# A change to a kernel

A Trainium2 kernel in Tile for eight cores. Each change is traced through the code before it is run; then its result is given, and at the end why.

## The inputs

From the reference program:

~~~python
D_MODEL = 1024
BATCH = 1
SEQ = 512
DEPTH = 1
N_META = 16
BLOCK_Q = 128
DIFF_HEADS = 8
DIFF_HEAD_DIM = 64
DIFF_V_DIM = 2 * DIFF_HEAD_DIM
DIFF_QK = DIFF_HEADS * 2 * DIFF_HEAD_DIM
DIFF_WIDTH = DIFF_HEADS * DIFF_V_DIM
SB_HEADS = 16
SB_HEAD_DIM = 64
SB_WIDTH = SB_HEADS * SB_HEAD_DIM
IN_SIZES = [DIFF_QK, DIFF_QK, DIFF_WIDTH, DIFF_WIDTH,
            SB_WIDTH, SB_WIDTH, SB_WIDTH, SB_WIDTH,
            D_MODEL, D_MODEL]
IN_OFFSETS = [int(v) for v in np.cumsum(IN_SIZES)[:-1]]
N_IN = int(sum(IN_SIZES))
DN_ALPHA = (2.0 * DEPTH) ** 0.25
DN_BETA = (8.0 * DEPTH) ** -0.25
LN_EPS = 1e-5
RMS_EPS = 1e-5
kernel_name = 'hybrid_diffattn_stickbreaking_gated_merge'
_drawn_inputs = setup_float32
def setup_float32(seed: int = 0) -> dict:
    key = jax.random.key(0)
    ks = jax.random.split(key, 14)
    f32 = jnp.float32
    x = jax.random.normal(ks[0], (BATCH, SEQ, D_MODEL), f32)
    meta_tokens = jax.random.normal(ks[1], (N_META, D_MODEL), f32)
    emb_ln_g = 1.0 + 0.02 * jax.random.normal(ks[2], (D_MODEL,), f32)
    emb_ln_b = 0.02 * jax.random.normal(ks[3], (D_MODEL,), f32)
    col_scale = np.concatenate([np.full((n,), DN_BETA if i in (2, 6) else 1.0, np.float32)
                                for i, n in enumerate(IN_SIZES)])
    w_in = jax.random.normal(ks[4], (DEPTH, D_MODEL, N_IN), f32) * (D_MODEL ** -0.5) * jnp.asarray(col_scale)
    b_gate = 0.01 * jax.random.normal(ks[5], (DEPTH, 2, D_MODEL), f32)
    diff_lambda = 0.1 * jax.random.normal(ks[6], (DEPTH, 4, DIFF_HEAD_DIM), f32)
    diff_subln_g = 1.0 + 0.02 * jax.random.normal(ks[7], (DEPTH, DIFF_V_DIM), f32)
    w_br_diff = jax.random.normal(ks[8], (DEPTH, DIFF_WIDTH, D_MODEL), f32) * (DIFF_WIDTH ** -0.5) * DN_BETA
    w_br_sb = jax.random.normal(ks[9], (DEPTH, SB_WIDTH, D_MODEL), f32) * (SB_WIDTH ** -0.5) * DN_BETA
    w_out = jax.random.normal(ks[10], (DEPTH, D_MODEL, D_MODEL), f32) * (D_MODEL ** -0.5) * DN_BETA
    ln_g = 1.0 + 0.02 * jax.random.normal(ks[11], (DEPTH, D_MODEL), f32)
    ln_b = 0.02 * jax.random.normal(ks[12], (DEPTH, D_MODEL), f32)
    return {'x': x, 'meta_tokens': meta_tokens, 'emb_ln_g': emb_ln_g, 'emb_ln_b': emb_ln_b,
            'w_in': w_in, 'b_gate': b_gate, 'diff_lambda': diff_lambda, 'diff_subln_g': diff_subln_g,
            'w_br_diff': w_br_diff, 'w_br_sb': w_br_sb, 'w_out': w_out, 'ln_g': ln_g, 'ln_b': ln_b}
def setup_float32(seed=0):
    import zlib
    import numpy as np
    out = dict(_drawn_inputs(seed))
    spreads = {}
    factors = {'meta_tokens': 4.293,
     'emb_ln_g': 2.765,
     'emb_ln_b': 2.734,
     'b_gate': 34.679,
     'diff_lambda': 5.519,
     'diff_subln_g': 34.807,
     'ln_g': 7.984,
     'ln_b': 8.168}
    for name, (base, spread) in spreads.items():
        noise = np.random.default_rng([zlib.crc32(name.encode()), seed]).standard_normal(out[name].shape)
        drawn = base * np.exp(spread * noise) if base else spread * noise
        out[name] = __import__('jax').numpy.asarray(drawn.astype(out[name].dtype))
    for name, factor in factors.items():
        out[name] = (out[name] * factor).astype(out[name].dtype)
    return out
def setup_inputs():
    return {k: jnp.asarray(v).astype(jnp.bfloat16) for k, v in setup_float32(0).items()}
~~~

## The kernel

This version passes the check below. Lines that stand in the diff are not repeated here, as marked.

~~~python
import numpy as np
import ml_dtypes
from concourse import mybir, bass
AF = mybir.ActivationFunctionType
ALU = mybir.AluOpType
bf = mybir.dt.bfloat16
f32 = mybir.dt.float32
f32r = mybir.dt.float32r
EPS = 1e-5
ALPHA = 2.0 ** 0.25
NEG = -1e30
GROUPS = [list(range(8))]
Q0 = [max(0, 128 * j - 16) for j in range(5)]
NC = [512 - q for q in Q0]
OFF = [0, 512, 912, 1184, 1328]
def input_shard_spec():
    return {}
def _consts():
    p = np.arange(128)
    ident = np.eye(128, dtype=np.float32)
# ... lines 21 to 30 stand in the diff
def kernel(tc, ins, outs):
    nc = tc.nc
    out = outs[0]
    x = ins["x"]
    pid = nc.partition_id()
    blob_h, fold_h, alibi_h = _consts()
    blob_d = nc.inline_tensor(blob_h, name="cblob")
    fold_d = nc.inline_tensor(fold_h, name="cfold")
# ... lines 39 to 97 stand in the diff
            rowg[nm] = sb.tile([128, 512], bf, name="r" + nm)
# ... lines 99 to 222 stand in the diff
                for jj in range(j + 1, 5):
                    d = Q0[jj] - Q0[j]
                    nc.tensor.matmul(zcols(j, h, d, d + NC[jj]), lhsT=negones[:], rhs=spt[:, h, OFF[jj]:OFF[jj] + NC[jj]],
# ... lines 226 to 234 stand in the diff
        lps = sb.tile([128, 2], f32, name="lps")
        nc.vector.reduce_sum(lps[:], lpp[:], axis=mybir.AxisListType.X)
        lpe = sb.tile([128, 2], f32, name="lpe")
        nc.scalar.activation(lpe[:], lps[:], AF.Exp)
# ... lines 239 to 301 stand in the diff
                nc.scalar.activation(Pc[:, 0:L], E[:, 0:L], AF.Exp, bias=nm[:], scale=-1.0, accum_out=ss[:])
                r = sm.tile([128, 1], f32, name="r")
                nc.vector.reciprocal(r[:], ss[:])
                d = wk.tile([128, 128], bf, name=f"dg{c}")
                if c == 0:
                    nc.vector.tensor_scalar(d[:], ident, r[:], None, op0=ALU.mult)
                else:
# ... lines 309 to 403 stand in the diff
~~~

## The check

Each version is built for the chip and then run in the instruction-level simulator with its race detector on. The run must end, and the outputs must be finite and agree with the reference within bounds. A version can fail by a data race, a semaphore race, a deadlock, NaN or inf, wrong values, a read of memory that it has not written, or a refusal by the build. The simulator fills memory that was never written with NaN and refuses most reads of bytes that still belong to an earlier tile. Tile gives a tile its slot at its first write; tiles of one tag take their slots in the order in which the code first writes them, while other ready work may be reordered; a deadlock over slots is found when the kernel is built.

## Change 1, to the kernel above

~~~diff
--- before.py
+++ after.py
@@ -21,10 +21,11 @@
     negtri = -(p[:, None] >= p[None, :]).astype(np.float32)
     c = np.arange(144)
     mask = np.where(p[:, None] < c[None, :], 0.0, NEG).astype(np.float32)
-    blob = np.concatenate([ident, negtri, mask], axis=1).astype(ml_dtypes.bfloat16)
+    grp = 0.125 * (p[:, None] // 8 == p[None, :] // 8).astype(np.float32)
+    blob = np.concatenate([ident, negtri, mask, grp], axis=1).astype(ml_dtypes.bfloat16)
     same = (p[:, None] % 64 == p[None, :] % 64).astype(np.float32)
     sign = np.where(p < 64, 0.5, -0.5).astype(np.float32)
-    fold = np.concatenate([0.5 * same, same * sign[:, None]], axis=1).astype(np.float32)
+    fold = np.concatenate([0.5 * same, same * sign[:, None], ident], axis=1).astype(np.float32)
     slopes = 2.0 ** (-8.0 * np.arange(1, 9) / 8)
     alibi = (slopes[:, None] * np.arange(528)[None, :]).astype(np.float32)
     return blob, fold, alibi
@@ -39,59 +40,64 @@
     alibi_d = nc.inline_tensor(alibi_h, name="calibi")
     import contextlib
     es = contextlib.ExitStack()
+    ET = mybir.EngineType
     with es:
-        es.enter_context(nc.allow_non_contiguous_dma(reason="small parameter vectors"))
+        es.enter_context(nc.allow_non_contiguous_dma(reason="column blocks"))
         sb = es.enter_context(tc.sbuf_pool(name="sb", bufs=1))
         wk = es.enter_context(tc.sbuf_pool(name="wk", bufs=2))
-        sm = es.enter_context(tc.sbuf_pool(name="sm", bufs=4))
-        big = es.enter_context(tc.psum_pool(name="big", bufs=3))
-        pp = es.enter_context(tc.psum_pool(name="pp", bufs=2))
-        def bigt():
-            return big.tile([128, 1024], f32, name="big")
+        sm = es.enter_context(tc.sbuf_pool(name="sm", bufs=6))
+        pp = es.enter_context(tc.psum_pool(name="pp", bufs=8))
         def pt():
             return pp.tile([128, 512], f32, name="p")
-        xt = []
-        for j in range(5):
-            t = sb.tile([128, 1024], bf, name=f"x{j}")
-            if j == 0:
-                nc.sync.dma_start(out=t[0:16, :], in_=ins["meta_tokens"][:, :])
-                nc.sync.dma_start(out=t[16:128, :], in_=x[0, 0:112, :])
-            elif j < 4:
-                nc.sync.dma_start(out=t[:, :], in_=x[0, 128 * j - 16:128 * j + 112, :])
-            else:
-                nc.sync.dma_start(out=t[0:16, :], in_=x[0, 496:512, :])
-            xt.append(t)
-        blob = sb.tile([128, 400], bf, name="blob")
+        def ptb():
+            return pp.tile([128, 1024], bf, name="p")
+        xt = [sb.tile([128, 1024], bf, name=f"x{j}") for j in range(4)]
+        x4 = sb.tile([128, 128], bf, name="x4")
+        blob = sb.tile([128, 528], bf, name="blob")
+        rows = sb.tile([19, 128], bf, name="rows")
+        nc.sync.dma_start(out=xt[0][0:16, :], in_=ins["meta_tokens"][:, :])
+        nc.sync.dma_start(out=xt[0][16:128, :], in_=x[0, 0:112, :])
+        nc.scalar.dma_start(out=xt[1][:, :], in_=x[0, 112:240, :])
+        nc.sync.dma_start(out=xt[2][:, :], in_=x[0, 240:368, :])
+        nc.scalar.dma_start(out=xt[3][:, :], in_=x[0, 368:496, :])
+        nc.sync.dma_start(out=x4[:], in_=x[0, 496:512, :].rearrange("r (k p) -> (r k) p", p=128))
         nc.scalar.dma_start(out=blob[:], in_=blob_d[:, :])
+        nc.scalar.dma_start(out=rows[0:8, :], in_=ins["emb_ln_g"].rearrange("(k p) -> k p", p=128))
         ident = blob[:, 0:128]
         maskneg = blob[:, 256:400]
-        gcol = sb.tile([128, 8], bf, name="gcol")
-        nc.scalar.dma_start(out=gcol[:], in_=ins["emb_ln_g"].rearrange("(k p) -> p k", p=128))
-        bcol = sb.tile([128, 8], bf, name="bcol")
-        nc.scalar.dma_start(out=bcol[:], in_=ins["emb_ln_b"].rearrange("(k p) -> p k", p=128))
         wv_ = ins["w_in"][0].rearrange("(k p) (b c) -> p k b c", p=128, b=10)
         wblk = {}
-        def load_w(b, eng):
+        def load_w(b):
             t = sb.tile([128, 8, 128], bf, name=f"w{b}")
-            eng.dma_start(out=t[:], in_=wv_[:, :, b, bass.ds(pid * 128, 128)])
+            nc.sync.dma_start(out=t[:], in_=wv_[:, :, b, bass.ds(pid * 128, 128)])
             wblk[b] = t
-        load_w(4, nc.sync)
-        load_w(5, nc.sync)
+        load_w(4)
+        nc.sync.dma_start(out=rows[8:16, :], in_=ins["emb_ln_b"].rearrange("(k p) -> k p", p=128))
+        nc.sync.dma_start(out=rows[16:17, :], in_=ins["diff_subln_g"][:, :])
+        nc.sync.dma_start(out=rows[17:19, :], in_=ins["b_gate"][0, :, bass.ds(pid * 128, 128)])
+        load_w(5)
+        load_w(0)
+        load_w(1)
         wvt = sb.tile([128, 8, 2, 128], bf, name="wvt")
         nc.sync.dma_start(out=wvt[:, :, 1, :], in_=wv_[:, :, 6, bass.ds(pid * 128, 128)])
         nc.sync.dma_start(out=wvt[:, :, 0, :], in_=wv_[:, :, 2, bass.ds(pid * 128, 128)])
-        for b in (0, 1, 8, 9, 7, 3):
-            load_w(b, nc.sync)
         Bt = sb.tile([128, 528], f32, name="Bt")
-        nc.scalar.dma_start(out=Bt[:], in_=alibi_d[bass.ds(pid, 1), :].to_broadcast([128, 528]))
-        fold = sb.tile([128, 256], f32, name="fold")
-        nc.scalar.dma_start(out=fold[:], in_=fold_d[:, :])
+        nc.sync.dma_start(out=Bt[:], in_=alibi_d[bass.ds(pid, 1), :].to_broadcast([128, 528]))
         lp = sb.tile([128, 4, 64], bf, name="lp")
-        nc.scalar.dma_start(out=lp[:], in_=ins["diff_lambda"][0:1].to_broadcast([128, 4, 64]))
-        sgc = sb.tile([128, 1], bf, name="sgc")
-        nc.scalar.dma_start(out=sgc[:], in_=ins["diff_subln_g"].rearrange("a p -> p a"))
-        bgc = sb.tile([128, 2], bf, name="bgc")
-        nc.scalar.dma_start(out=bgc[:], in_=ins["b_gate"][0].rearrange("t (b p) -> p t b", p=128)[:, :, bass.ds(pid, 1)])
+        nc.sync.dma_start(out=lp[:], in_=ins["diff_lambda"][0:1].to_broadcast([128, 4, 64]))
+        for b in (7, 3, 8, 9):
+            load_w(b)
+        wtail = {}
+        for nm in ("w_br_sb", "w_br_diff", "w_out"):
+            t = sb.tile([128, 8, 1024], bf, name="t" + nm)
+            wtail[nm] = t
+        def load_tail(nm):
+            src = ins[nm][0].rearrange("(k p) c -> p k c", p=128)
+            for hh in range(2):
+                nc.sync.dma_start(out=wtail[nm][:, 4 * hh:4 * hh + 4, :], in_=src[:, 4 * hh:4 * hh + 4, :])
+        load_tail("w_br_sb")
+        fold = sb.tile([128, 384], f32, name="fold")
+        nc.sync.dma_start(out=fold[:], in_=fold_d[:, :])
         xr = sb.tile([128, 512], bf, name="xr")
         rowg = {}
         for nm in ("emb_ln_g", "emb_ln_b", "ln_g", "ln_b"):
@@ -99,124 +105,174 @@
         for h in range(2):
             hs = slice(64 * h, 64 * h + 64)
             cs = slice(512 * h, 512 * h + 512)
-            nc.scalar.dma_start(out=xr[hs, :], in_=x[0, bass.ds(pid * 64, 64), cs])
+            nc.sync.dma_start(out=xr[hs, :], in_=x[0, bass.ds(pid * 64, 64), cs])
             for nm in rowg:
                 v = ins[nm] if len(ins[nm].shape) == 1 else ins[nm][0]
-                nc.scalar.dma_start(out=rowg[nm][hs, :], in_=v[cs].partition_broadcast(64))
-        wtail = {}
-        for nm in ("w_br_sb", "w_br_diff", "w_out"):
-            t = sb.tile([128, 8, 1024], bf, name="t" + nm)
-            wtail[nm] = t
-            src = ins[nm][0].rearrange("(k p) c -> p k c", p=128)
-            for hh in range(2):
-                nc.sync.dma_start(out=t[:, 4 * hh:4 * hh + 4, :], in_=src[:, 4 * hh:4 * hh + 4, :])
+                nc.sync.dma_start(out=rowg[nm][hs, :], in_=v[cs].partition_broadcast(64))
+        load_tail("w_br_diff")
+        load_tail("w_out")
+        hT = sb.tile([128, 8, 528], bf, name="hT")
+        mhalf = sb.tile([128, 1], f32, name="mhalf")
+        m1 = sb.tile([128, 128], f32, name="m1")
+        grp = sb.tile([128, 128], f32, name="grp")
         negtri = sb.tile([128, 128], f32r, name="negtri")
-        nc.gpsimd.tensor_copy(negtri[:], blob[:, 128:256])
-        m1 = sb.tile([128, 128], f32, name="m1")
-        nc.gpsimd.memset(m1[:], -1.0)
         negones = sb.tile([128, 128], f32r, name="negones")
-        nc.gpsimd.tensor_copy(negones[:], m1[:])
-        mhalf = sb.tile([128, 1], f32, name="mhalf")
-        nc.gpsimd.memset(mhalf[:], -0.5)
-        nc.gpsimd.affine_select(out=Bt[:, 384:528], in_=Bt[:, 384:528], pattern=[[-1, 144]],
-                                compare_op=ALU.is_ge, fill=NEG, base=16, channel_multiplier=1)
-        def rsqrt_pool(dst, src, n):
+        def rsqrt_pool(dst, src, n=128, neg=False):
             e = sm.tile([128, 1], f32, name="rsq")
-            nc.gpsimd.tensor_scalar(e[:n], src, EPS, 1.0, op0=ALU.add, op1=ALU.mult)
+            nc.gpsimd.tensor_scalar(e[:n], src, -1.0 if neg else 1.0, EPS, op0=ALU.mult, op1=ALU.add)
             nc.gpsimd.tensor_tensor(dst, e[:n], mhalf[:n], op=ALU.pow)
-        hT = sb.tile([128, 8, 528], bf, name="hT")
-        tpA = big.tile([128, 4, 512], bf, name="big")
-        tpB = big.tile([128, 4, 512], bf, name="big")
-        tpC = big.tile([128, 8, 16], bf, name="big")
-        for j in range(5):
-            n = 128 if j < 4 else 16
-            st = sm.tile([128, 2, 6], f32, name="st")
-            nc.vector.bn_stats(st[:n, 0, :], xt[j][:n, 0:512])
-            nc.vector.bn_stats(st[:n, 1, :], xt[j][:n, 512:1024])
-            mv = sm.tile([128, 2], f32, name="mv")
-            nc.vector.bn_aggr(mv[:n], st[:n].rearrange("p a b -> p (a b)"))
-            rs = sm.tile([128, 1], f32, name="rs")
-            rsqrt_pool(rs[:n], mv[:n, 1:2], n)
-            xh = wk.tile([128, 1024], bf, name="xh")
-            nc.vector.tensor_scalar(xh[:n], xt[j][:n, :], mv[:n, 0:1], rs[:n], op0=ALU.subtract, op1=ALU.mult)
+        warm = sb.tile([128, 512], bf, name="warm")
+        nc.vector.memset(warm[:], 0.0)
+        with tc.manual_schedule(engines={ET.DVE, ET.Activation, ET.Pool, ET.PE}):
+            nc.gpsimd.memset(mhalf[:], -0.5)
+            nc.gpsimd.memset(m1[:], -1.0)
+            nc.gpsimd.tensor_copy(negones[:], m1[:])
+            wp = pt()
+            for i in range(8):
+                nc.tensor.matmul(wp[:], lhsT=warm[:, 0:128], rhs=warm[:], start=True, stop=True)
+            mean, rstd = {}, {}
+            junk = sb.tile([128, 1024], bf, name="junk")
+            def stats_dve(j):
+                st = sm.tile([128, 2, 6], f32, name="st")
+                nc.vector.bn_stats(st[:, 0, :], xt[j][:, 0:512])
+                nc.vector.bn_stats(st[:, 1, :], xt[j][:, 512:1024])
+                mv = sm.tile([128, 2], f32, name="mv")
+                nc.vector.bn_aggr(mv[:], st[:].rearrange("p a b -> p (a b)"))
+                mean[j] = mv[:, 0:1]
+                rstd[j] = sm.tile([128, 1], f32, name="rs")
+                rsqrt_pool(rstd[j][:], mv[:, 1:2])
+            asum = {}
+            def stats_act(j):
+                asum[j] = sm.tile([128, 2], f32, name="as")
+                nc.scalar.activation(junk[:], xt[j][:], AF.Identity, scale=1.0 / 1024, accum_out=asum[j][:, 0:1])
+                nc.scalar.activation(junk[:], xt[j][:], AF.Square, scale=1.0 / 32, accum_out=asum[j][:, 1:2])
+            def stats_fin(j):
+                m2 = asum[j]
+                nv = sm.tile([128, 1], f32, name="nv")
+                nc.vector.scalar_tensor_tensor(nv[:], m2[:, 0:1], m2[:, 0:1], m2[:, 1:2], op0=ALU.mult, op1=ALU.subtract)
+                mean[j] = m2[:, 0:1]
+                rstd[j] = sm.tile([128, 1], f32, name="rs")
+                rsqrt_pool(rstd[j][:], nv[:], neg=True)
+            xh = {}
+            def apply(j):
+                xh[j] = sb.tile([128, 1024], bf, name=f"xh{j}")
+                nc.vector.tensor_scalar(xh[j][:], xt[j][:], mean[j], rstd[j][:], op0=ALU.subtract, op1=ALU.mult)
+            tp = {}
+            def transp(j):
+                g = j // 2
+                if g not in tp:
+                    tp[g] = (ptb(), ptb())
+                for k in range(8):
+                    o = 256 * (k % 4) + 128 * (j % 2)
+                    nc.tensor.transpose(tp[g][k // 4][:, o:o + 128], xh[j][:, 128 * k:128 * k + 128], ident)
+            def evac(g, k, act):
+                src = tp[g][k // 4][:, 256 * (k % 4):256 * (k % 4) + 256]
+                dst = hT[:, k, 256 * g:256 * g + 256]
+                if act:
+                    nc.scalar.activation(dst, src, AF.Identity, bias=cols[:, 8 + k:9 + k], scale=cols[:, k:k + 1])
+                else:
+                    nc.vector.tensor_scalar(dst, src, cols[:, k:k + 1], cols[:, 8 + k:9 + k], op0=ALU.mult, op1=ALU.add)
+            stats_dve(0)
+            stats_act(1)
+            stats_dve(2)
+            nc.gpsimd.tensor_copy(grp[:], blob[:, 400:528])
+            stats_fin(1)
+            apply(0)
+            transp(0)
+            st4 = sm.tile([128, 6], f32, name="st4")
+            nc.vector.bn_stats(st4[:], x4[:])
+            mv4 = sm.tile([128, 2], f32, name="mv4")
+            nc.vector.bn_aggr(mv4[:], st4[:])
+            nc.vector.scalar_tensor_tensor(mv4[:, 1:2], mv4[:, 0:1], mv4[:, 0:1], mv4[:, 1:2], op0=ALU.mult, op1=ALU.add)
+            ps4 = pt()
+            nc.tensor.matmul(ps4[:, 0:2], lhsT=grp[:], rhs=mv4[:], start=True, stop=True)
+            rowp = ptb()
+            nc.tensor.transpose(rowp[:, 0:19], rows[:, :], ident[:19, :19])
+            apply(1)
+            cols = sb.tile([128, 19], f32, name="cols")
+            nc.vector.tensor_copy(cols[:], rowp[:, 0:19])
+            transp(1)
+            stats_act(3)
+            m4 = sm.tile([128, 2], f32, name="m4")
+            nc.vector.tensor_copy(m4[:], ps4[:, 0:2])
+            nv4 = sm.tile([128, 1], f32, name="nv4")
+            nc.vector.scalar_tensor_tensor(nv4[:], m4[:, 0:1], m4[:, 0:1], m4[:, 1:2], op0=ALU.mult, op1=ALU.subtract)
+            rs4 = sm.tile([128, 1], f32, name="rs4")
+            rsqrt_pool(rs4[:], nv4[:], neg=True)
+            apply(2)
+            transp(2)
+            stats_fin(3)
+            for k in (0, 2):
+                evac(0, k, False)
+                evac(0, k + 1, True)
+            xh4 = sb.tile([128, 128], bf, name="xh4")
+            nc.vector.tensor_scalar(xh4[:], x4[:], m4[:, 0:1], rs4[:], op0=ALU.subtract, op1=ALU.mult)
+            tp4 = ptb()
+            nc.tensor.transpose(tp4[:, 0:128], xh4[:], ident)
+            apply(3)
+            transp(3)
+            for k in (4, 6):
+                evac(0, k, False)
+                evac(0, k + 1, True)
+            t4 = sb.tile([128, 16, 8], f32, name="t4")
+            nc.vector.tensor_tensor(t4[:], tp4[:, 0:128].rearrange("p (r k) -> p r k", k=8), cols[:, 0:8].unsqueeze(1).to_broadcast([128, 16, 8]), op=ALU.mult)
+            nc.vector.tensor_tensor(hT[:, :, 512:528].rearrange("p k r -> p r k"), t4[:], cols[:, 8:16].unsqueeze(1).to_broadcast([128, 16, 8]), op=ALU.add)
+            nc.gpsimd.tensor_copy(negtri[:], blob[:, 128:256])
             for k in range(8):
-                if j < 4:
-                    dst = (tpA if k < 4 else tpB)[:, k % 4, 128 * j:128 * j + 128]
-                else:
-                    dst = tpC[:, k, :]
-                nc.tensor.transpose(dst, xh[:n, 128 * k:128 * k + 128], ident[:n, :n])
-        gcf = sb.tile([128, 8], f32, name="gcf")
-        nc.vector.tensor_copy(gcf[:], gcol[:])
-        bcf = sb.tile([128, 8], f32, name="bcf")
-        nc.vector.tensor_copy(bcf[:], bcol[:])
-        for k in range(8):
-            src = (tpA if k < 4 else tpB)[:, k % 4, :]
-            if k % 2 == 0:
-                nc.scalar.activation(hT[:, k, 0:512], src, AF.Identity, bias=bcf[:, k:k + 1], scale=gcf[:, k:k + 1])
-            else:
-                nc.vector.tensor_scalar(hT[:, k, 0:512], src, gcf[:, k:k + 1], bcf[:, k:k + 1], op0=ALU.mult, op1=ALU.add)
-        for k in range(8):
-            nc.vector.tensor_scalar(hT[:, k, 512:528], tpC[:, k, :], gcf[:, k:k + 1], bcf[:, k:k + 1], op0=ALU.mult, op1=ALU.add)
-        def projT(w, c0, c1, dst_ps):
-            for k in range(8):
-                nc.tensor.matmul(dst_ps, lhsT=w[:, k, :], rhs=hT[:, k, c0:c1], start=(k == 0), stop=(k == 7))
-        def q_proj(b, name):
-            p = pt()
-            projT(wblk[b], 16, 528, p[:])
-            t = sb.tile([128, 512], bf, name=name)
-            nc.scalar.activation(t[:], p[:], AF.Copy, scale=0.125)
-            return t
-        def k_proj(b, name, pad):
-            p = pt()
-            projT(wblk[b], 0, 512, p[:])
-            t = sb.tile([128, 640], bf, name=name)
-            if pad:
-                nc.vector.memset(t[:, 528:640], 0.0)
-            nc.vector.tensor_copy(t[:, 0:512], p[:])
-            p2 = pt()
-            projT(wblk[b], 512, 528, p2[:, 0:16])
-            nc.vector.tensor_copy(t[:, 512:528], p2[:, 0:16])
-            return t
-        qs = q_proj(4, "qs")
-        ks = k_proj(5, "ks", True)
-        zt = [bigt() for _ in range(3)]
+                evac(1, k, k % 2 == 1)
+            def projT(w, pieces, dst_ps):
+                for (c0, c1, d) in pieces:
+                    for k in range(8):
+                        nc.tensor.matmul(dst_ps[:, d:d + c1 - c0], lhsT=w[:, k, :], rhs=hT[:, k, c0:c1], start=(k == 0), stop=(k == 7))
+            QA, QB, QF = (16, 256, 0), (256, 528, 240), (16, 528, 0)
+            KA, KB, KF, KC = (0, 256, 0), (256, 512, 256), (0, 512, 0), (512, 528, 0)
+            pq, pk, pk2 = pt(), pt(), pt()
+            projT(wblk[4], [QA], pq)
+            projT(wblk[5], [KA], pk)
+            projT(wblk[4], [QB], pq)
+            projT(wblk[5], [KB], pk)
+            projT(wblk[5], [KC], pk2)
+        qs = sb.tile([128, 512], f32r, name="qs")
+        ks = sb.tile([128, 640], f32r, name="ks")
+        nc.gpsimd.memset(m1[:, 0:112], 0.0)
+        nc.gpsimd.tensor_copy(ks[:, 528:640], m1[:, 0:112])
+        nc.scalar.activation(qs[:], pq[:], AF.Copy, scale=0.125)
+        nc.vector.tensor_copy(ks[:, 0:512], pk[:])
+        nc.vector.tensor_copy(ks[:, 512:528], pk2[:, 0:16])
+        zt = [[pt() for _ in range(2)] for _ in range(3)]
         def zcols(j, h, c0=0, c1=None):
             c1 = NC[j] if c1 is None else c1
-            t = zt[min(j, 2)]
-            base = 512 * h + (OFF[j] - OFF[2] if j >= 2 else 0)
-            return t[:, base + c0:base + c1]
-        for j in range(5):
+            base = OFF[j] - OFF[2] if j >= 2 else 0
+            return zt[min(j, 2)][h][:, base + c0:base + c1]
+        for js in ((2, 3, 4), (1,), (0,)):
+            for j in js:
+                for h in range(2):
+                    hs = slice(64 * h, 64 * h + 64)
+                    nc.tensor.matmul(zcols(j, h), lhsT=ks[hs, 128 * j:128 * j + 128], rhs=qs[hs, Q0[j]:512],
+                                     start=(j <= 2), stop=False, skip_group_check=True)
+            for j in js:
+                for h in range(2):
+                    if j == 0:
+                        nc.tensor.matmul(zcols(0, h, 0, 128), lhsT=ident, rhs=maskneg[:, 16:144], start=False, stop=False, skip_group_check=True)
+                    else:
+                        n = min(144, NC[j])
+                        nc.tensor.matmul(zcols(j, h, 0, n), lhsT=ident, rhs=maskneg[:, 0:n], start=False, stop=False, skip_group_check=True)
+        spt = sb.tile([128, 2, 1344], f32r, name="spt")
+        SO, SN = [0, 512, 912], [512, 400, 432]
+        for i in (2, 1, 0):
             for h in range(2):
-                hs = slice(64 * h, 64 * h + 64)
-                nc.tensor.matmul(zcols(j, h), lhsT=ks[hs, 128 * j:128 * j + 128], rhs=qs[hs, Q0[j]:512],
-                                 start=(j <= 2), stop=False, skip_group_check=True)
-        for j in range(5):
-            for h in range(2):
-                if j == 0:
-                    nc.tensor.matmul(zcols(0, h, 0, 128), lhsT=ident, rhs=maskneg[:, 16:144], start=False, stop=False, skip_group_check=True)
-                else:
-                    n = min(144, NC[j])
-                    nc.tensor.matmul(zcols(j, h, 0, n), lhsT=ident, rhs=maskneg[:, 0:n], start=False, stop=False, skip_group_check=True)
-        spt = sb.tile([128, 2, 1344], f32r, name="spt")
-        def z3(i):
-            n = [512, 400, 432][i]
-            return zt[i][:].rearrange("p (h c) -> p h c", h=2)[:, :, 0:n]
-        def s3(t, i):
-            n = [512, 400, 432][i]
-            o = [0, 512, 912][i]
-            return t[:, :, o:o + n]
-        for i in (2, 1, 0):
-            nc.scalar.activation(s3(spt, i), z3(i), AF.Softplus)
-        vd = sb.tile([128, 5, 128], bf, name="vd")
-        vs = sb.tile([128, 5, 128], bf, name="vs")
-        for j in range(5):
-            n = 128 if j < 4 else 16
-            p = pt()
-            for k in range(8):
-                nc.tensor.matmul(p[:n, 0:256], lhsT=hT[:, k, 128 * j:128 * j + n], rhs=wvt[:, k, :, :].rearrange("p a b -> p (a b)"),
-                                 start=(k == 0), stop=(k == 7))
-            nc.vector.tensor_copy(vd[:n, j, :], p[:n, 0:128])
-            nc.vector.tensor_copy(vs[:n, j, :], p[:n, 128:256])
+                nc.scalar.activation(spt[:, h, SO[i]:SO[i] + SN[i]], zt[i][h][:, 0:SN[i]], AF.Softplus)
+        qd = sb.tile([128, 512], f32r, name="qd")
+        kd = sb.tile([128, 528], f32r, name="kd")
+        pq = pt()
+        projT(wblk[0], [QF], pq)
+        nc.vector.tensor_scalar(qd[:], pq[:], 0.125, None, op0=ALU.mult)
+        pk = pt()
+        projT(wblk[1], [KF], pk)
+        nc.vector.tensor_copy(kd[:, 0:512], pk[:])
+        pk2 = pt()
+        projT(wblk[1], [KC], pk2)
+        nc.vector.tensor_copy(kd[:, 512:528], pk2[:, 0:16])
         for j in (4, 3, 2, 1, 0):
             for h in range(2):
                 nc.tensor.matmul(zcols(j, h), lhsT=negtri[:], rhs=spt[:, h, OFF[j]:OFF[j] + NC[j]], start=False, stop=(j == 4), skip_group_check=True)
@@ -226,9 +282,19 @@
                                      start=False, stop=(jj == 4), skip_group_check=True)
         aT = sb.tile([128, 2, 1344], bf, name="aT")
         for i in (2, 1, 0):
-            nc.scalar.activation(s3(aT, i), z3(i), AF.Exp)
-        qd = q_proj(0, "qd")
-        kd = k_proj(1, "kd", False)
+            for h in range(2):
+                nc.scalar.activation(aT[:, h, SO[i]:SO[i] + SN[i]], zt[i][h][:, 0:SN[i]], AF.Exp)
+        vt = sb.tile([128, 5, 256], bf, name="vt")
+        vd, vs = vt[:, :, 0:128], vt[:, :, 128:256]
+        for j in range(5):
+            n = 128 if j < 4 else 16
+            p = pt()
+            for k in range(8):
+                nc.tensor.matmul(p[:n, 0:256], lhsT=hT[:, k, 128 * j:128 * j + n], rhs=wvt[:, k, :, :].rearrange("p a b -> p (a b)"),
+                                 start=(k == 0), stop=(k == 7))
+            nc.vector.tensor_copy(vt[:n, j, :], p[:n, 0:256])
+        nc.gpsimd.affine_select(out=Bt[:, 384:528], in_=Bt[:, 384:528], pattern=[[-1, 144]],
+                                compare_op=ALU.is_ge, fill=NEG, base=16, channel_multiplier=1)
         lpp = sb.tile([128, 2, 64], f32, name="lpp")
         nc.vector.tensor_tensor(lpp[:, 0, :], lp[:, 0, :], lp[:, 1, :], op=ALU.mult)
         nc.vector.tensor_tensor(lpp[:, 1, :], lp[:, 2, :], lp[:, 3, :], op=ALU.mult)
@@ -239,63 +305,38 @@
         nlam = sb.tile([128, 1], f32, name="nlam")
         nc.vector.tensor_tensor(nlam[:], lpe[:, 1:2], lpe[:, 0:1], op=ALU.subtract)
         nc.vector.tensor_scalar(nlam[:], nlam[:], -0.2, None, op0=ALU.add)
-        def tanh_of(b, name, bias=None):
-            p = pt()
-            projT(wblk[b], 16, 528, p[:])
-            th = wk.tile([128, 512], f32, name="th")
-            if bias is None:
-                nc.scalar.activation(th[:], p[:], AF.Tanh, scale=0.5)
-            else:
-                nc.scalar.activation(th[:], p[:], AF.Tanh, bias=bias, scale=0.5)
-            return p, th
-        def silu2(b, name):
-            p, th = tanh_of(b, name)
-            t = sb.tile([128, 512], bf, name=name)
-            nc.vector.scalar_tensor_tensor(t[:], th[:], 1.0, p[:], op0=ALU.add, op1=ALU.mult)
-            return t
-        g2s = silu2(7, "g2s")
-        yp = pt()
-        for j in range(5):
-            n = 128 if j < 4 else 16
-            for h in range(2):
-                nc.tensor.matmul(yp[64 * h:64 * h + 64, Q0[j]:512], lhsT=vs[:n, j, 64 * h:64 * h + 64],
-                                 rhs=aT[:n, h, OFF[j]:OFF[j] + NC[j]], start=(j == 0), stop=(j == 4), skip_group_check=True)
-        YsT = sb.tile([128, 512], bf, name="YsT")
-        nc.vector.scalar_tensor_tensor(YsT[:], yp[:], 0.5, g2s[:], op0=ALU.mult, op1=ALU.mult)
-        def a2a(src, name):
-            dst = sb.tile([128, 8, 64], bf, name=name)
-            with tc.collective(replica_groups=GROUPS, shared_outs=[dst[:]], sems=1) as cc:
-                inc = cc.remote_dma_broadcast_einops(dst[:], src[:].rearrange("p (s f) -> p s f", s=8), remote_sem=cc.sems[0], rearrange="R p S f -> S p R f")
-                cc.wait_inc(cc.sems[0], inc, acquire=[dst[:]])
-            return dst
-        YsA = a2a(YsT, "YsA")
-        g2d0 = silu2(3, "g2d0")
-        sg4 = sb.tile([128, 1], f32, name="sg4")
-        nc.vector.tensor_scalar(sg4[:], sgc[:], 0.4, None, op0=ALU.mult)
-        g2d = sb.tile([128, 512], bf, name="g2d")
-        nc.vector.tensor_scalar(g2d[:], g2d0[:], sg4[:], None, op0=ALU.mult)
-        YdT = sb.tile([128, 512], bf, name="YdT")
-        for i in range(4):
+        ex = {nm: sb.tile([128, 8, 64], bf, name="x" + nm) for nm in ("ys", "md", "ms", "yd")}
+        oa = sb.tile([128, 8, 512], bf, name="oa")
+        cc = es.enter_context(tc.collective(replica_groups=GROUPS, shared_outs=[t[:] for t in ex.values()] + [oa[:]], sems=5))
+        sem = dict(zip(list(ex) + ["oa"], cc.sems))
+        inc = {}
+        def send(nm, src):
+            inc[nm] = cc.remote_dma_broadcast_einops(ex[nm][:], src[:].rearrange("p (s f) -> p s f", s=8), remote_sem=sem[nm], rearrange="R p S f -> S p R f")
+        def recv(nm):
+            cc.wait_inc(sem[nm], inc[nm], acquire=[ex[nm][:]])
+        E = {}
+        def scores(i):
             L = 144 + 128 * i
             qsl = slice(128 * i, 128 * i + 128)
-            S = []
-            if L <= 512:
-                t = bigt()
+            lo = max(0, L - 512)
+            S = [pt(), pt()]
+            if lo:
+                S0 = pt()
                 for c in range(2):
-                    S.append(t[:, 512 * c:512 * c + L])
-                    nc.tensor.matmul(S[c], lhsT=qd[64 * c:64 * c + 64, qsl], rhs=kd[64 * c:64 * c + 64, 0:L], start=True, stop=True)
-            else:
-                tt = [bigt(), bigt()]
-                for c in range(2):
-                    S.append(tt[c][:, 496:1024])
-                    nc.tensor.matmul(tt[c][:, 496:512], lhsT=qd[64 * c:64 * c + 64, qsl], rhs=kd[64 * c:64 * c + 64, 0:16], start=True, stop=True)
-                for c in range(2):
-                    nc.tensor.matmul(tt[c][:, 512:1024], lhsT=qd[64 * c:64 * c + 64, qsl], rhs=kd[64 * c:64 * c + 64, 16:528], start=True, stop=True)
+                    nc.tensor.matmul(S0[:, 16 * c:16 * c + 16], lhsT=qd[64 * c:64 * c + 64, qsl], rhs=kd[64 * c:64 * c + 64, 0:lo], start=True, stop=True)
+            for c in range(2):
+                nc.tensor.matmul(S[c][:, 0:L - lo], lhsT=qd[64 * c:64 * c + 64, qsl], rhs=kd[64 * c:64 * c + 64, lo:L], start=True, stop=True)
             P, dg = [], []
             for c in range(2):
                 E = wk.tile([128, 528], f32, name=f"E{c}")
                 nm = sm.tile([128, 1], f32, name="nm")
-                nc.vector.tensor_tensor_reduce(out=E[:, 0:L], in0=S[c], in1=Bt[:, 528 - L:528], scale=-1.0, scalar=3.0e38,
+                init = 3.0e38
+                if lo:
+                    nm0 = sm.tile([128, 1], f32, name="nm0")
+                    nc.vector.tensor_tensor_reduce(out=E[:, 0:lo], in0=S0[:, 16 * c:16 * c + 16], in1=Bt[:, 528 - L:528 - L + lo], scale=-1.0, scalar=init,
+                                                   op0=ALU.add, op1=ALU.min, accum_out=nm0[:])
+                    init = nm0[:]
+                nc.vector.tensor_tensor_reduce(out=E[:, lo:L], in0=S[c][:, 0:L - lo], in1=Bt[:, 528 - L + lo:528], scale=-1.0, scalar=init,
                                                op0=ALU.add, op1=ALU.min, accum_out=nm[:])
                 Pc = wk.tile([128, 528], bf, name=f"P{c}")
                 ss = sm.tile([128, 1], f32, name="ss")
@@ -309,95 +350,139 @@
                     nc.vector.tensor_scalar(d[:], ident, r[:], nlam[:], op0=ALU.mult, op1=ALU.mult)
                 P.append(Pc)
                 dg.append(d)
-            at = bigt()
+            return P, dg
+        YdT = sb.tile([128, 512], bf, name="YdT")
+        def softmax_out(i, P, dg, g2d):
+            qsl = slice(128 * i, 128 * i + 128)
+            nt = i + 2
             AT = wk.tile([128, 640], bf, name="AT")
-            nt = i + 2
-            for j in range(nt):
-                n = 128 if j < nt - 1 else 16
-                for c in range(2):
-                    nc.tensor.matmul(at[:n, 128 * j:128 * j + 128], lhsT=P[c][:, 128 * j:128 * j + n], rhs=dg[c][:],
-                                     start=(c == 0), stop=(c == 1))
-            w = 128 * (nt - 1)
-            nc.vector.tensor_copy(AT[:, 0:w], at[:, 0:w])
-            nc.scalar.copy(AT[:16, w:w + 128], at[:16, w:w + 128])
+            at = pt()
             y = pt()
             for j in range(nt):
                 n = 128 if j < nt - 1 else 16
+                o = at[:n, 128 * j:128 * j + 128] if j < nt - 1 else y[:n, 128:256]
+                for c in range(2):
+                    nc.tensor.matmul(o, lhsT=P[c][:, 128 * j:128 * j + n], rhs=dg[c][:], start=(c == 0), stop=(c == 1))
+            w = 128 * (nt - 1)
+            nc.vector.tensor_copy(AT[:, 0:w], at[:, 0:w])
+            nc.scalar.copy(AT[:16, w:w + 128], y[:16, 128:256])
+            for j in range(nt):
+                n = 128 if j < nt - 1 else 16
                 nc.tensor.matmul(y[:, 0:128], lhsT=AT[:n, 128 * j:128 * j + 128], rhs=vd[:n, j, :], start=(j == 0), stop=(j == nt - 1))
-            junk = wk.tile([128, 128], bf, name="junk")
+            jk = wk.tile([128, 128], bf, name="jk")
             ssq = sm.tile([128, 1], f32, name="ssq")
-            nc.scalar.activation(junk[:], y[:, 0:128], AF.Square, scale=128.0 ** -0.5, accum_out=ssq[:])
+            nc.scalar.activation(jk[:], y[:, 0:128], AF.Square, scale=128.0 ** -0.5, accum_out=ssq[:])
             rr = sm.tile([128, 1], f32, name="rr")
-            rsqrt_pool(rr[:], ssq[:], 128)
+            rsqrt_pool(rr[:], ssq[:])
             yn = wk.tile([128, 128], bf, name="yn")
             nc.vector.tensor_scalar(yn[:], y[:, 0:128], rr[:], None, op0=ALU.mult)
-            yt = pp.tile([128, 128], bf, name="p")
-            nc.tensor.transpose(yt[:], yn[:], ident)
-            nc.vector.tensor_tensor(YdT[:, qsl], yt[:], g2d[:, qsl], op=ALU.mult)
-        YdA = a2a(YdT, "YdA")
+            yt = ptb()
+            nc.tensor.transpose(yt[:, 0:128], yn[:], ident)
+            nc.vector.tensor_tensor(YdT[:, qsl], yt[:, 0:128], g2d[:, qsl], op=ALU.mult)
+        def tanh_of(b, bias=None):
+            p = pt()
+            projT(wblk[b], [QF], p)
+            th = wk.tile([128, 512], f32, name="th")
+            if bias is None:
+                nc.scalar.activation(th[:], p[:], AF.Tanh, scale=0.5)
+            else:
+                nc.scalar.activation(th[:], p[:], AF.Tanh, bias=bias, scale=0.5)
+            return p, th
+        def silu2(b, name):
+            p, th = tanh_of(b)
+            t = sb.tile([128, 512], bf, name=name)
+            nc.vector.scalar_tensor_tensor(t[:], th[:], 1.0, p[:], op0=ALU.add, op1=ALU.mult)
+            return t
+        order = (3, 2, 1, 0)
+        sc = {}
+        sc[3] = scores(3)
+        sc[2] = scores(2)
+        g2d0 = silu2(3, "g2d0")
+        sg4 = sb.tile([128, 1], f32, name="sg4")
+        nc.vector.tensor_scalar(sg4[:], cols[:, 16:17], 0.4, None, op0=ALU.mult)
+        g2d = sb.tile([128, 512], bf, name="g2d")
+        nc.vector.tensor_scalar(g2d[:], g2d0[:], sg4[:], None, op0=ALU.mult)
+        softmax_out(3, *sc[3], g2d)
+        sc[1] = scores(1)
+        softmax_out(2, *sc[2], g2d)
+        sc[0] = scores(0)
+        softmax_out(1, *sc[1], g2d)
+        softmax_out(0, *sc[0], g2d)
+        send("yd", YdT)
+        g2s = silu2(7, "g2s")
+        yp = pt()
+        for j in range(5):
+            n = 128 if j < 4 else 16
+            for h in range(2):
+                nc.tensor.matmul(yp[64 * h:64 * h + 64, Q0[j]:512], lhsT=vs[:n, j, 64 * h:64 * h + 64],
+                                 rhs=aT[:n, h, OFF[j]:OFF[j] + NC[j]], start=(j == 0), stop=(j == 4), skip_group_check=True)
+        YsT = sb.tile([128, 512], bf, name="YsT")
+        nc.vector.scalar_tensor_tensor(YsT[:], yp[:], 0.5, g2s[:], op0=ALU.mult, op1=ALU.mult)
+        send("ys", YsT)
         hb = sb.tile([128, 2], f32, name="hb")
-        nc.vector.tensor_scalar(hb[:], bgc[:], 0.5, None, op0=ALU.mult)
-        mA = []
-        for t_, b in ((0, 8), (1, 9)):
-            p, th = tanh_of(b, "m", bias=hb[:, t_:t_ + 1])
+        nc.vector.tensor_scalar(hb[:], cols[:, 17:19], 0.5, None, op0=ALU.mult)
+        for t_, (nm, b) in enumerate((("md", 8), ("ms", 9))):
+            p, th = tanh_of(b, bias=hb[:, t_:t_ + 1])
             sgm = sb.tile([128, 512], bf, name=f"sg{t_}")
             nc.vector.tensor_scalar(sgm[:], th[:], 0.5, 0.5, op0=ALU.mult, op1=ALU.add)
-            mA.append(a2a(sgm, f"mA{t_}"))
-        def fold_stats(src, nm):
+            send(nm, sgm)
+        def fold_stats(src):
             st = sm.tile([128, 6], f32, name="fst")
             nc.vector.bn_stats(st[:], src)
             mv = sm.tile([128, 2], f32, name="fmv")
             nc.vector.bn_aggr(mv[:], st[:])
             ps = pt()
             nc.tensor.matmul(ps[:, 0:2], lhsT=fold[:, 0:128], rhs=mv[:], start=True, stop=True)
-            nc.tensor.matmul(ps[:, 4:5], lhsT=fold[:, 128:256], rhs=mv[:, 0:1], start=True, stop=True)
-            md = sm.tile([128, 5], f32, name="fmd")
-            nc.vector.tensor_copy(md[:, 0:2], ps[:, 0:2])
-            nc.vector.tensor_copy(md[:, 4:5], ps[:, 4:5])
+            nc.tensor.matmul(ps[:, 2:3], lhsT=fold[:, 128:256], rhs=mv[:, 0:1], start=True, stop=True)
+            md = sm.tile([128, 3], f32, name="fmd")
+            nc.vector.tensor_copy(md[:], ps[:, 0:3])
             vv = sm.tile([128, 1], f32, name="fvv")
-            nc.vector.scalar_tensor_tensor(vv[:], md[:, 4:5], md[:, 4:5], md[:, 1:2], op0=ALU.mult, op1=ALU.add)
+            nc.vector.scalar_tensor_tensor(vv[:], md[:, 2:3], md[:, 2:3], md[:, 1:2], op0=ALU.mult, op1=ALU.add)
             rs = sm.tile([128, 1], f32, name="frs")
-            rsqrt_pool(rs[:], vv[:], 128)
+            rsqrt_pool(rs[:], vv[:])
             return md, rs
-        md, rs = fold_stats(xr[:], "e")
+        md, rs = fold_stats(xr[:])
         hr = sb.tile([128, 512], f32, name="hr")
-        nc.vector.tensor_scalar(hr[:], xr[:], md[:, 0:1], rs[:], op0=ALU.subtract, op1=ALU.mult)
-        nc.vector.tensor_tensor(hr[:], hr[:], rowg["emb_ln_g"][:], op=ALU.mult)
-        nc.vector.tensor_tensor(hr[:], hr[:], rowg["emb_ln_b"][:], op=ALU.add)
-        nc.vector.tensor_scalar(hr[:], hr[:], ALPHA, None, op0=ALU.mult)
-        def branch(w, YA):
+        hrr = sb.tile([128, 512], f32r, name="hrr")
+        nc.vector.scalar_tensor_tensor(hr[:], xr[:], md[:, 0:1], rowg["emb_ln_g"][:], op0=ALU.subtract, op1=ALU.mult)
+        nc.vector.scalar_tensor_tensor(hr[:], hr[:], rs[:], rowg["emb_ln_b"][:], op0=ALU.mult, op1=ALU.add)
+        nc.vector.tensor_scalar(hrr[:], hr[:], ALPHA, None, op0=ALU.mult)
+        identr = sb.tile([128, 128], f32r, name="identr")
+        nc.gpsimd.tensor_copy(identr[:], ident)
+        po = pt()
+        nc.tensor.matmul(po[:], lhsT=identr[:], rhs=hrr[:], start=True, stop=False, skip_group_check=True)
+        def branch(w, YA, half):
             p = pt()
-            for cb in range(8):
+            for cb in range(4):
                 for R in range(8):
-                    nc.tensor.matmul(p[:, 64 * cb:64 * cb + 64], lhsT=w[:, R, 128 * cb:128 * cb + 128], rhs=YA[:, R, :],
+                    nc.tensor.matmul(p[:, 64 * cb:64 * cb + 64], lhsT=w[:, R, 512 * half + 128 * cb:512 * half + 128 * cb + 128], rhs=YA[:, R, :],
                                      start=(R == 0), stop=(R == 7))
-            return p
-        pS = branch(wtail["w_br_sb"], YsA)
-        ms = sb.tile([128, 512], f32, name="ms")
-        nc.vector.tensor_tensor(ms[:], pS[:], mA[1][:].rearrange("p a b -> p (a b)"), op=ALU.mult)
-        pD = branch(wtail["w_br_diff"], YdA)
-        mdm = sb.tile([128, 512], f32, name="mdm")
-        nc.vector.tensor_tensor(mdm[:], pD[:], mA[0][:].rearrange("p a b -> p (a b)"), op=ALU.mult)
+            return p[:, 0:256]
+        recv("ys")
+        recv("md")
+        recv("ms")
+        ms = sb.tile([128, 2, 256], bf, name="ms")
+        for half in range(2):
+            p = branch(wtail["w_br_sb"], ex["ys"], half)
+            nc.vector.tensor_tensor(ms[:, half, :], p, ex["ms"][:, 4 * half:4 * half + 4, :].rearrange("p a b -> p (a b)"), op=ALU.mult)
+        recv("yd")
         mg = sb.tile([128, 8, 64], bf, name="mg")
-        nc.vector.tensor_tensor(mg[:].rearrange("p a b -> p (a b)"), mdm[:], ms[:], op=ALU.add)
-        po = pt()
+        mdm = sb.tile([128, 2, 256], bf, name="mdm")
+        for half in range(2):
+            p = branch(wtail["w_br_diff"], ex["yd"], half)
+            nc.vector.tensor_tensor(mdm[:, half, :], p, ex["md"][:, 4 * half:4 * half + 4, :].rearrange("p a b -> p (a b)"), op=ALU.mult)
+            nc.vector.tensor_tensor(mg[:, 4 * half:4 * half + 4, :].rearrange("p a b -> p (a b)"), mdm[:, half, :], ms[:, half, :], op=ALU.add)
         for k in range(8):
             for h in range(2):
                 nc.tensor.matmul(po[64 * h:64 * h + 64, :], lhsT=mg[:, k, :], rhs=wtail["w_out"][:, k, 512 * h:512 * h + 512],
-                                 start=(k == 0), stop=(k == 7))
-        zr = sb.tile([128, 512], f32, name="zr")
-        nc.vector.tensor_tensor(zr[:], po[:], hr[:], op=ALU.add)
-        md, rs = fold_stats(zr[:], "o")
-        zn = sb.tile([128, 512], bf, name="zn")
-        nc.vector.tensor_scalar(zn[:], zr[:], md[:, 0:1], rs[:], op0=ALU.subtract, op1=ALU.mult)
-        zg = sb.tile([128, 512], bf, name="zg")
-        nc.vector.tensor_tensor(zg[:], zn[:], rowg["ln_g"][:], op=ALU.mult)
+                                 start=False, stop=(k == 7), skip_group_check=True)
+        md, rs = fold_stats(po[:])
+        zg = sb.tile([128, 512], f32, name="zg")
+        nc.vector.scalar_tensor_tensor(zg[:], po[:], md[:, 0:1], rowg["ln_g"][:], op0=ALU.subtract, op1=ALU.mult)
         ob = sb.tile([128, 512], bf, name="ob")
-        nc.vector.tensor_tensor(ob[:], zg[:], rowg["ln_b"][:], op=ALU.add)
-        oa = sb.tile([128, 8, 512], bf, name="oa")
-        with tc.collective(replica_groups=GROUPS, shared_outs=[oa[:]], sems=1) as cc:
-            inc = cc.remote_dma_broadcast_einops(oa[:], ob[:], remote_sem=cc.sems[0], repeat="R p f -> S p R f")
-            cc.wait_inc(cc.sems[0], inc, acquire=[oa[:]])
+        nc.vector.scalar_tensor_tensor(ob[:], zg[:], rs[:], rowg["ln_b"][:], op0=ALU.mult, op1=ALU.add)
+        n = cc.remote_dma_broadcast_einops(oa[:], ob[:], remote_sem=sem["oa"], repeat="R p f -> S p R f")
+        cc.wait_inc(sem["oa"], n, acquire=[oa[:]])
         ov = out[0].rearrange("(R r) (h c) -> h r R c", r=64, h=2)
         nc.sync.dma_start(out=ov[0], in_=oa[0:64])
         nc.scalar.dma_start(out=ov[1], in_=oa[64:128])
~~~

### Trace

1. The hunks in order.
- Constants: `blob` gains `grp` (400 to 528 columns); `fold` gains `ident` (256 to 384).
- Pools and loads: `big` goes, `pp` becomes 8 one-bank slots under tag "p", `sm` goes from 4 to 6. `x4` [128,128] and `rows` [19,128] are new, and DMAs are reordered.
- Statistics and projections: a `manual_schedule` block with `warm`, `xh0..3`, `tp`, `cols`, `grp`, `ps4`, `tp4`, then pieces QA/QB/KA/KB/KC.
- Stick-breaking: `qs`, `ks`, `qd`, `kd` become f32r; `zt[i][h]` is one bank each.
- Values: one tile `vt`. Collective: one context with five semaphores.
- Softmax: `scores` with `S0`, `nm0`; `softmax_out` with `at`, `y`.
- Tail: `po` is seeded by `identr`/`hrr`, `branch` works in halves, and the layer norms are fused.

2. Constants and small rows. `rows` is filled at 0:8, 8:16, 16:17 and 17:19, so all 19 partitions are written before `transpose(rowp[:, 0:19], rows[:, :], ident[:19, :19])`. `cols` then holds g in 0:8, b in 8:16, the subln gain in 16 and the gate biases in 17:19, as the later reads `cols[:, 16:17]` and `cols[:, 17:19]` expect. The 19 two-byte outputs are an odd count; the Trainium skill's PSUM page says the half-word after the last is zeroed, and column 19 is not read.

3. Does the 16-row tail get right statistics? Partition of `x4` is 8r+k. `mv4` becomes (mean, var+mean²); `grp` is 0.125 inside each group of 8, so `m4` is the row's mean and E[x²]. `nv4` is mean²−E[x²], negated again by `neg=True`. The transpose puts (r k) on the free axis, and `cols[:, 0:8]` broadcasts over r. The write to `hT[:, :, 512:528]` has shape p r k. This closes. `stats_act` gives sum(x/1024) and sum((x/32)²), the mean and E[x²]; this closes too.

4. Transposes. For j=0, k=0, o=0; for j=1, k=3, o=896 to 1024; j=3 repeats this in `tp[1]`. `evac(g,k)` reads 256 columns at 256*(k%4) into `hT[:, k, 256*g:...]`. All eight k are evacuated for both g, and every `hT` column is written before QB and KB read it. `evac` uses `cols` only in calls after its assignment.

5. Slots of "p" in the fixed-order block. First writes are `wp`, two `tp[0]`, `ps4`, `rowp`, two `tp[1]`, `tp4`: eight. `pq` then takes a freed slot, `wp` having only matmuls as users; `pk` and `pk2` follow `cols`, `m4` and the `evac(0,...)` reads, all earlier in code. No cycle. After it, six z tiles are held until the Exp, leaving two for `pq`, `pk`, `pk2` and the `vt` products, each freed by its own copy. In softmax, `scores(3)` takes three, `scores(2)` two, then `p`, `at`, `y`, `yt`; S tiles end with their reduction. Tags P0/P1 have two slots: `scores(1)` stands after `softmax_out(3)`. This closes.

6. PSUM bits in `pq`. QA fills 0:240 and is finished before QB's `start=True` clears the bank's bits; data stay, by the PSUM page. In `zt[2][h]`, j=2 starts, and j=3 (272:416) and j=4 (416:432) overwrite on clear bits. `po` is started once over 128 partitions and 512 columns; all later matmuls use `start=False` and add. In `y`, columns 128:256 are completed before columns 0:128 start. These close.

7. Row tiles. Matmuls with K=64 at partitions 0 and 64 land in different row groups of the array. Which banks do they write? For z, `zcols(j, h)` goes to `zt[..][h]`, so rows 0:64 (h=0) and rows 64:128 (h=1) write different banks. The mask matmuls have K=128 and overlap both groups. For S, `S = [pt(), pt()]` gives c=0 and c=1 separate banks. These close.

8. The remaining K=64 pair is in `scores(3)`: i=3, L=528, lo=16. `S0 = pt()` is one bank, and the loop issues `nc.tensor.matmul(S0[:, 16 * c:16 * c + 16], lhsT=qd[64 * c:64 * c + 64, qsl], rhs=kd[64 * c:64 * c + 64, 0:lo], ...)`. For c=0 the operands start at partition 0, row tile 0, output columns 0:16. For c=1 they start at partition 64, row tile 64, output columns 16:32. Both write all 128 partitions of the same bank, back to back, with no instruction between.

9. Does anything order these two writes? No operand depends on the other matmul, and both are on TensorE. Tile gives two TensorE instructions in one bank queue order only, and that is named as insufficient across row tiles. The Trainium skill's TensorE page says different row groups run concurrently, with starts about 4 ns apart, while the PSUM page says different row tiles may not access one bank at the same time and that the hardware does not arbitrate: the collision is measured from 4 fp32 columns per matmul. Here there are 16. The removed code wrote `tt[c][:, 496:512]`, with `tt = [bigt(), bigt()]`, so each c had its own banks. The new shared `S0` therefore creates a bank conflict. The second pair, into `S[c]`, does not undo it.

10. Could f32r timing keep them apart? The skill does not say that f32r matmuls at different row tiles serialize, so this does not close the question.

11. Other places in `scores`. The init `scalar=init` becomes `nm0[:]` for the second reduction: an fp32 [128,1] written just before, chaining the minimum over 16 and 512 columns. The arithmetic is right; the Trainium skill does not say whether that field takes a pointer. `E[:, 0:16]` and `E[:, 16:528]` are both written before Exp.

12. Space: the sb pool sums to about 170 KiB in thousand-byte terms (about 169,500 bytes), wk adds about 21,400 and sm a few thousand, under about 212,800. No refusal there.

13. Collective. Five semaphores serve five sends; each `recv` waits on its own, with acquire on its own tile. `YdT`, `YsT`, `sg0`, `sg1` and `ob` are not rewritten after sending. `ex["ms"][:, 4*half:...]` matches the column blocks of `branch`. The context stays open to the kernel's end, after the reads of `oa`. No semaphore is shared, so this closes.

14. Tail arithmetic. `hrr` is ((xr−mean)·g·rs+b)·ALPHA, and `po` adds it through the identity. `zg` and `ob` give (po−mean)·g·rs+b. `fold_stats` squares the half-difference from column 2. The values agree with the removed code.

15. Weighing. The layout, slots, bits and semaphores close. One access does not: the two unordered row-tile matmuls into `S0`, met at `scores(3)`, before any output. A lesser risk is a build refusal of the pointer init. The forecast is a PSUM bank conflict between the two `S0` matmuls.

Verdict before the run: it fails with a data race (chance of passing: 33 in 100).

### Result

The version failed with a data race.

~~~text
concourse.bass_interp.WorkerRaceCondition: Worker process crashed during simulation: 1 (exit code 1), 2 (exit code 1), 3 (exit code 1), 4 (exit code 1), 5 (exit code 1), 6 (exit code 1), 7 (exit code 1), 8 (exit code 1)
Worker 1 raised bass_rust.PsumBankConflict: PSUM bank conflict (core 0): PE WRITE(p_555) and the earlier PE WRITE(p_555) both use PSUM bank 4, partitions 0-31, and nothing orders them: the earlier instruction is PE instruction #354 and engine PE is only synchronized with PE instructions through #263. PSUM collision: two Tensor Engine matmuls from different row tiles (stationary operands at SBUF partitions 0 and 64, tiling mode 64x128) write the same PSUM bank quadrant (partitions 0-127 and 0-127) without ordering. The PE array runs different row tiles of one tiling mode concurrently; on trn2 t [cut]
Prior Instruction I-556 :  PE Matmult wait:S[Activation_88]>=24 out=[dt.float32@p_555_set:[[512, 128], [1, 16]]] in=[dt.float32r@kd_412_set:[[528, 64], [1, 16]], dt.float32r@qd_411_set+384:[[512, 64], [1, 128]]] start_tensor_calc=True stop_tensor_calc=True tile_size=(64, 128) tile_position=(0, 0)  layer=timed_kernel
Current Instruction I-557 :  PE Matmult out=[dt.float32@p_555_set+16:[[512, 128], [1, 16]]] in=[dt.float32r@kd_412_set+33792:[[528, 64], [1, 16]], dt.float32r@qd_411_set+33152:[[512, 64], [1, 128]]] start_tensor_calc=True stop_tensor_calc=True tile_size=(64, 128) tile_position=(64, 0)  update:S[PE_88]+=2 layer=timed_kernel
Prior Instruction Traceback:
File "kernel.py", line 398, in kernel
sc[3] = scores(3)
File "kernel.py", line 326, in scores
nc.tensor.matmul(S0[:, 16 * c:16 * c + 16], lhsT=qd[64 * c:64 * c + 64, qsl], rhs=kd[64 * c:64 * c + 64, 0:lo], start=True, stop=True)
~~~

## Trying a fix

Steps 8 and 9 found this fault. I-556 and I-557 both write p_555, bank 4, which is `S0`: 16 columns at offset 0 and 16 at +16, from row tiles (0, 0) and (64, 0). The message is cut. Each c needs its own bank.

~~~diff
--- before.py
+++ after.py
@@ -322,7 +322,7 @@
             S = [pt(), pt()]
             if lo:
-                S0 = pt()
+                S0 = [pt(), pt()]
                 for c in range(2):
-                    nc.tensor.matmul(S0[:, 16 * c:16 * c + 16], lhsT=qd[64 * c:64 * c + 64, qsl], rhs=kd[64 * c:64 * c + 64, 0:lo], start=True, stop=True)
+                    nc.tensor.matmul(S0[c][:, 0:lo], lhsT=qd[64 * c:64 * c + 64, qsl], rhs=kd[64 * c:64 * c + 64, 0:lo], start=True, stop=True)
             for c in range(2):
                 nc.tensor.matmul(S[c][:, 0:L - lo], lhsT=qd[64 * c:64 * c + 64, qsl], rhs=kd[64 * c:64 * c + 64, lo:L], start=True, stop=True)
@@ -334,5 +334,5 @@
                 if lo:
                     nm0 = sm.tile([128, 1], f32, name="nm0")
-                    nc.vector.tensor_tensor_reduce(out=E[:, 0:lo], in0=S0[:, 16 * c:16 * c + 16], in1=Bt[:, 528 - L:528 - L + lo], scale=-1.0, scalar=init,
+                    nc.vector.tensor_tensor_reduce(out=E[:, 0:lo], in0=S0[c][:, 0:lo], in1=Bt[:, 528 - L:528 - L + lo], scale=-1.0, scalar=init,
                                                    op0=ALU.add, op1=ALU.min, accum_out=nm0[:])
                     init = nm0[:]
~~~

The two 16-column matmuls now write separate live tiles, hence separate banks, and `S[0]` and `S[1]` already are separate. `scores(3)` takes four of the eight slots and `scores(2)` two; each is freed by its own reduction, so no slot cycle arises. The z and `yp` matmuls keep row tiles out of a shared bank. What remains is unseen code after this point: the chained minimum through `nm0`, the single collective and the `po` seed. These make a second fault possible but unlikely. Chance of passing: 80 in 100.

The patched version passed the check.

The run confirms the repair: with one bank per c the check ends clean, so it found no second fault behind the first. The patch cures the conflict and adds no order between the two matmuls. It gives up only the packing of both 16-column pieces in one bank: `scores(3)` now takes four of the eight slots instead of three. The code shows no other place to mend. The patched version was not run on a chip.

## Why change 1 failed

The deciding rule is on the Trainium skill's PSUM page: different row tiles may not write one bank at the same time, and software must order them; disjoint columns do not help. Before the change `tt = [bigt(), bigt()]` gave each c its own banks. A chip would be harmed: that page measures error 1004 from 4 fp32 columns per matmul, and each matmul here writes 16. This kernel was not run on a chip.

The trace in hindsight. Steps 8 and 9 decided it, and they hold.

Step 13 is loosely worded in "each `recv` waits on its own": `cc.wait_inc` here only declares the count, and it is the later reads and writes of the acquired tile that wait for it. Its conclusion stands.

The failing version was built and reached the simulator, which settles the slots and the space for it. The patched version takes one slot more and also passed. It keeps `scalar=init` with the pointer `nm0[:]`, which settles the question left open in step 11.

To carry over. When a change merges two PSUM tiles into column ranges of one, check the start partitions of the operands of the matmuls that write it: Operands of one tiling mode that start in different row groups, such as K=64 slices at partitions 0 and 64, make different row tiles, and their writes to the same quadrant need separate banks or an ordering.
